# A change to a kernel

A Trainium2 kernel in raw Bass. Each change is traced through the code before it is run; then its result is given, and at the end why.

## The inputs

From the reference program:

~~~python
D_MODEL = 1024
BATCH = 1
SEQ = 2048
DEPTH = 1
MEM_LEN = 256
SB_HEADS = 4
SB_HEAD_DIM = 128
SB_WIDTH = SB_HEADS * SB_HEAD_DIM
Q_BLOCK = 128
POOL_WINDOWS = (2, 4, 8, 16)
POOL_GROUPS = 4
POOL_GROUP_DIM = 128
POOL_WIDTH = POOL_GROUPS * POOL_GROUP_DIM
LRU_BLOCKS = 8
LRU_BLOCK_DIM = 64
LRU_WIDTH = LRU_BLOCKS * LRU_BLOCK_DIM
CONV_WIDTH = 4
LRU_C = 8.0
XA_HEADS = 4
XA_HEAD_DIM = 128
XA_WIDTH = XA_HEADS * XA_HEAD_DIM
N_BRANCH = 4
BRANCH_WIDTH = 512
DN_ALPHA = (2 * DEPTH) ** 0.25
DN_BETA = (8 * DEPTH) ** -0.25
LN_EPS = 1e-5
SPLIT_SIZES = (SB_WIDTH, SB_WIDTH, SB_WIDTH, SB_WIDTH, POOL_WIDTH, POOL_WIDTH, LRU_WIDTH, LRU_WIDTH, XA_WIDTH, XA_WIDTH, N_BRANCH * D_MODEL)
IN_WIDTH = 10 * 512 + N_BRANCH * D_MODEL
kernel_name = 'hybrid_stickbreak_pool_rglru_memxattn'
_drawn_inputs = setup_inputs
def setup_inputs(seed: int = 0) -> dict:
    key = jax.random.key(seed)
    ks = jax.random.split(key, 20)
    f32 = jnp.float32
    nrm = lambda k, shape, fan_in, mult=1.0: jax.random.normal(k, shape, f32) * (fan_in ** -0.5) * mult
    x = jax.random.normal(ks[0], (BATCH, SEQ, D_MODEL), f32)
    mem = jax.random.normal(ks[1], (BATCH, MEM_LEN, D_MODEL), f32)
    w_in = nrm(ks[2], (DEPTH, D_MODEL, IN_WIDTH), D_MODEL)
    w_pool = nrm(ks[3], (DEPTH, POOL_GROUPS, POOL_GROUP_DIM, POOL_GROUP_DIM), POOL_GROUP_DIM)
    pool_scale = 1.0 + 0.02 * jax.random.normal(ks[4], (DEPTH, POOL_WIDTH), f32)
    conv_w = nrm(ks[5], (DEPTH, CONV_WIDTH, LRU_WIDTH), CONV_WIDTH)
    conv_b = 0.01 * jax.random.normal(ks[6], (DEPTH, LRU_WIDTH), f32)
    w_rg = nrm(ks[7], (DEPTH, LRU_BLOCKS, LRU_BLOCK_DIM, LRU_BLOCK_DIM), LRU_BLOCK_DIM)
    b_rg = 0.01 * jax.random.normal(ks[8], (DEPTH, LRU_WIDTH), f32)
    w_ig = nrm(ks[9], (DEPTH, LRU_BLOCKS, LRU_BLOCK_DIM, LRU_BLOCK_DIM), LRU_BLOCK_DIM)
    b_ig = 0.01 * jax.random.normal(ks[10], (DEPTH, LRU_WIDTH), f32)
    a_c = jax.random.uniform(ks[11], (DEPTH, LRU_WIDTH), f32, minval=0.9, maxval=0.999)
    sig = a_c ** (1.0 / LRU_C)
    lru_L = jnp.log(sig) - jnp.log1p(-sig)
    w_mem_kv = nrm(ks[12], (DEPTH, D_MODEL, 2 * XA_WIDTH), D_MODEL)
    w_branch = nrm(ks[13], (DEPTH, N_BRANCH, BRANCH_WIDTH, D_MODEL), BRANCH_WIDTH, DN_BETA)
    w_out = nrm(ks[14], (DEPTH, D_MODEL, D_MODEL), D_MODEL, DN_BETA)
    ln_g = 1.0 + 0.02 * jax.random.normal(ks[15], (DEPTH, D_MODEL), f32)
    ln_b = 0.02 * jax.random.normal(ks[16], (DEPTH, D_MODEL), f32)
    return {'x': x, 'mem': mem, 'w_in': w_in, 'w_pool': w_pool, 'pool_scale': pool_scale,
            'conv_w': conv_w, 'conv_b': conv_b, 'w_rg': w_rg, 'b_rg': b_rg, 'w_ig': w_ig, 'b_ig': b_ig,
            'lru_L': lru_L, 'w_mem_kv': w_mem_kv, 'w_branch': w_branch, 'w_out': w_out,
            'ln_g': ln_g, 'ln_b': ln_b}
def setup_inputs(seed=0):
    import zlib
    import numpy as np
    out = dict(_drawn_inputs(seed))
    spreads = {}
    factors = {'mem': 6.048,
     'pool_scale': 200.0,
     'conv_b': 200.0,
     'b_rg': 200.0,
     'b_ig': 200.0,
     'w_mem_kv': 5.701,
     'ln_g': 23.431,
     'ln_b': 23.421,
     'conv_w': 25.984,
     'w_rg': 64.0,
     'w_ig': 37.592,
     'lru_L': 44.536}
    for name, (base, spread) in spreads.items():
        noise = np.random.default_rng([zlib.crc32(name.encode()), seed]).standard_normal(out[name].shape)
        drawn = base * np.exp(spread * noise) if base else spread * noise
        out[name] = __import__('jax').numpy.asarray(drawn.astype(out[name].dtype))
    for name, factor in factors.items():
        out[name] = (out[name] * factor).astype(out[name].dtype)
    return out
~~~

## The kernel

This version passes the check below. Parts that the changes do not touch are left out, as marked.

~~~python
from contextlib import ExitStack
import concourse.bass as bass
from concourse import mybir
F32 = mybir.dt.float32
F32R = mybir.dt.float32r
ALU = mybir.AluOpType
ACT = mybir.ActivationFunctionType
AX_X = mybir.AxisListType.X
P = 128
SEQ = 2048
D = 1024
MEM = 256
HALVES = 2
T = SEQ // HALVES
C = 512
NC = T // C
KD = D // P
# ... lines 18 to 20 left out
FT = D // P
TB = T // P
SCALE = float(P) ** -0.5
LN_EPS = 1e-5
LRU_C = 8.0
ALPHA = 2.0 ** 0.25
ROWS_UP = 4.0
# ... lines 28 to 46 left out
NU = 14
PLAIN = {B11: (0, 0), B11 + 1: (2, 0), B21: (4, 0), B21 + 1: (6, 0), B22: (4, 1), B22 + 1: (6, 1)}
PLACE = (0, 1, 2, 3, 8, 9, 4, 5, 6, 7, 10, 11, 12, 13)
SUM_ORDER = ((T1, T1 + 1, T3, T2, T4, T3 + 1, T2 + 1, T4 + 1), (T3, T3 + 1, T1, T1 + 1, T2, T2 + 1, T4, T4 + 1))
HI_ORDER = ((0, 1, 2, 3, 4, 10, 6, 5, 11, 7, 8, 9, 12, 13), (4, 5, 0, 1, 10, 11, 2, 3, 6, 7, 8, 9, 12, 13))
LO_ORDER = ((0, 1, 2, 3, 4, 6, 5, 7, 10, 8, 9, 11, 12, 13), (4, 5, 0, 1, 2, 3, 6, 7, 8, 9, 10, 11, 12, 13))
# ... lines 53 to 59 stand in the diff
PROMPT = (4, 5, 8, 9)
def wait_if(engine, semaphore, count):
    if count > 0:
        engine.wait_ge(semaphore, count)
def steps_of(half):
    out = []
# ... lines 66 to 71 left out
STEPS = [steps_of(h) for h in range(HALVES)]
# ... lines 73 to 95 left out
    part = sum(share_of(half, t) for t in range(min(s + 1, NS[half] + TAIL)))
# ... lines 97 to 107 left out
def build(nc, xt, xrow, memt, w8, w4, wgate, wpool, prm, cst, ln_g, ln_b, out):
    with ExitStack() as ctx:
# ... lines 110 to 113 left out
        def sem(name):
            return ctx.enter_context(nc.semaphore(name))
        XBH = [at(f"XBH{b}", 8 * PLACE[b], [2, C], F32R) for b in range(NU)]
        XBL = [at(f"XBL{b}", 8 * PLACE[b] + 4, [2, C], F32R) for b in range(NU)]
        XBS = {b: at(f"XBS{b}", 8 * PLACE[b] + 4, [2, C]) for b in range(NU) if b not in PLAIN}
        RAW = [at(f"RAW{p}", 112 + 4 * p, [KD, P]) for p in range(2)]
        WH1, WHS, WH2 = at("WH1", 120, [KD, P], F32R), at("WHS", 124, [2 * KD, P], F32R), at("WH2", 132, [4, P], F32R)
        WL1, WLS, WL2 = at("WL1", 134, [KD, P], F32R), at("WLS", 138, [2 * KD, P], F32R), at("WL2", 146, [4, P], F32R)
        SR = at("SR", 138, [2 * KD, P])
        R = 148
        RC = R + 71.25
# ... lines 125 to 130 left out
        IDENT = at("IDENT", RC + 1, [P])
        NEVER = at("NEVER", RC + 1.5, [P])
        COUNT = at("COUNT", RC + 2, [len(WINDOWS), HALO])
        PRM = at("PRM", RC + 2.25, [KB, P_ALL])
# ... lines 135 to 138 left out
        SM2 = at("SM2", RC + 2.90625, [64])
        STATS = at("STATS", RC + 3.15625, [TB, 12])
        ST = [at(f"ST{i}", R + 4 * i, [T]) for i in range(3)]
        STL = [at(f"STL{i}", R + 4 * i, [T], F32R) for i in range(3)]
# ... lines 143 to 152 left out
        VC = at("VC", R + 68.0625, [BLOCKS, 2, P], F32R)
        GT = [ST[1], ST[2], ST[0], at("GT3", R + 28, [T])]
        YH = [at(f"YH{h}", R + k, [T], F32R) for h, k in enumerate((40, 32, 36, 44))]
        MB = [at(f"MB{i}", R + 60.25 + 4 * i, [T]) for i in range(2)]
        PS = [at(f"PS{i}", R + 32 + 4.0625 * i, [HALO + T]) for i in range(2)]
        PLH = at("PLH", R + 40.125, [T], F32R)
        PLL = at("PLL", R + 44.125, [T], F32R)
        PU = at("PU", R + 48.25, [HALO + T])
        PG = [at(f"PG{i}", R + 52.3125 + 4 * i, [T]) for i in range(2)]
        WPR = at("WPR", R, [HEADS, P])
        WPH = at("WPH", R + 2, [HEADS, P], F32R)
        WPL = at("WPL", R + 28, [HEADS, P], F32R)
# ... lines 165 to 167 left out
        XC = [at(f"XC{i}", R + 32 + 4 * i, [T]) for i in range(2)]
# ... lines 169 to 171 left out
        WGR = at("WGR", R + 68.25, [P])
        XQH = at("XQH", R + 32, [T], F32R)
        PR = [at(f"PR{c}", R + 36 + 4 * c, [C // P, MEM]) for c in range(NC)]
        PTH = [at(f"PTH{c}", R + k, [MEM // P, C], F32R) for c, k in enumerate((44, 60.25))]
        PTL = [at(f"PTL{c}", R + k, [MEM // P, C], F32R) for c, k in enumerate((0, 64.25))]
        XQL = at("XQL", R + 48, [T], F32R)
        XQR = at("XQR", R + 48, [T])
        AG = [at(f"AG{i}", R + 52 + 4 * i, [T]) for i in range(2)]
        KM = [at(f"KM{i}", R + 68.25 + i, [MEM], F32R) for i in range(2)]
        VM = [at(f"VM{i}", R + k, [MEM // P, P], F32R) for i, k in enumerate((70.25, 28))]
        WO = [[at(f"WO{i}H", 32 * i, [KD, C], F32R), at(f"WO{i}L", 32 * i + 16, [KD, C], F32R)] for i in range(2)]
        MERGED = at("MERGED", 64, [FT, T])
        MH = [at(f"MH{i}", 96 + 4 * i, [KD, P], F32R) for i in range(2)]
        ML = [at(f"ML{i}", 104 + 4 * i, [KD, P], F32R) for i in range(2)]
        LNG = at("LNG", R + 28, [D])
        LNB = at("LNB", R + 16, [D])
        RES = [at(f"RES{i}", R + k, [D]) for i, k in enumerate((20, 64.25, 24))]
        OR = [at(f"OR{i}", k, [KD, P]) for i, k in enumerate((112, 116, 120, 134, 124, 138, 128, 142))]
        XBE = {b: at(f"XBE{b}", R + k, [2, C]) for b, k in ((T3, 0), (T3 + 1, 12), (T1, 4), (T1 + 1, 8))}
        XRAW = [at(f"XRAW{j}", R + 32 + 8 * j, [2, T]) for j in range(KD // 2)]
        CRAW = at("CRAW", 96, [C_ALL])
        MW = at("MW", 32, [MEM_TILES, KD, P])
        MRAW = at("MRAW", R + 8, [KD, MEM])
        KMA = [at(f"KMA{i}", R + 24 + 4 * i, [HEADS, MEM], F32R) for i in range(2)]
        VMA = [at(f"VMA{i}", R + k, [HEADS, MEM // P, P], F32R) for i, k in enumerate((16, 64.25))]
        pk_q = nc.dram_tensor("pk_q", (HALVES, HEADS, P, T), F32).ap()
# ... lines 198 to 203 left out
        def bank(name, n=1):
            return ctx.enter_context(nc.psum_tensor(name, [P, n * C], F32))
        J = [bank(f"J{i}") for i in range(3)]
        ZZ, JX, AO = bank("ZZ", 2), bank("JX"), bank("AO", 2)
        Z0, Z1, ACC, OB = ZZ[:, 0:C], ZZ[:, C:2 * C], AO[:, 0:C], AO[:, C:2 * C]
        ZB, TB_ = [Z0, Z1], [JX, ACC]
        BR = [[Z0, Z1], [ACC, OB]]
        KBANK = [ACC, OB, JX, J[2]]
        ROWS = J + [JX, Z0, Z1, ACC, OB]
        w_raw, w_hi, s_raw = [sem(f"w_raw{i}") for i in range(2)], sem("w_hi"), sem("s_raw")
        a_lo, s_lo, t_lo = sem("a_lo"), sem("s_lo"), sem("t_lo")
        pr_done, cp_done, ad_done = sem("pr_done"), sem("cp_done"), sem("ad_done")
        x_in, t_raw, x_hi, x_lo = [sem(f"x_in{i}") for i in range(KD // 2)], sem("t_raw"), sem("x_hi"), sem("x_lo")
        big_raw = [sem(f"big_raw{k}") for k in range(FT)]
        c_in, c_made, exp_l, small = sem("c_in"), sem("c_made"), sem("exp_l"), sem("small")
        m_in, mw_first = [sem(f"m_in{i}") for i in range(4)], sem("mw_first")
        mv_first, mv_second = sem("mv_first"), sem("mv_second")
        mk_hi, mk_kept = sem("mk_hi"), sem("mk_kept")
        mk_done, mk_free, mv_done, mv_free = sem("mk_done"), sem("mk_free"), sem("mv_done"), sem("mv_free")
        q_kept, k_kept, y_kept = sem("q_kept"), sem("k_kept"), sem("y_kept")
        v_kept = [sem("v_hi_kept"), sem("v_lo_kept")]
        k_hi, k_lo, q_in, q_hi, q_lo = sem("k_hi"), sem("k_lo"), sem("q_in"), sem("q_hi"), sem("q_lo")
        k_in, v_in = [sem(f"k_in{i}") for i in range(2)], sem("v_in")
        y_back = sem("y_back")
        v_tr, v_hi, v_blk = sem("v_tr"), sem("v_hi"), sem("v_blk")
        z_done, z_masked, share_done = sem("z_done"), sem("z_masked"), sem("share_done")
        scan_done, w_done, ones_made = sem("scan_done"), sem("w_done"), sem("ones_made")
        wt_done, wt_hi, wt_lo, pv_done = sem("wt_done"), sem("wt_hi"), sem("wt_lo"), sem("pv_done")
        sig, sil, y_f, y_hi, y_lo = sem("sig"), sem("sil"), sem("y_f"), sem("y_hi"), sem("y_lo")
        b_raw, b_hi, b_lo = [sem(f"b_raw{i}") for i in range(2)], sem("b_hi"), sem("b_lo")
        branch_done, gate_sig, mu_done, merged = sem("branch_done"), sem("gate_sig"), sem("mu_done"), sem("merged")
        m_kept, mb_in, m_back = [sem(f"m_kept{i}") for i in range(2)], [sem(f"mb_in{i}") for i in range(2)], sem("m_back")
        pw_in, pw_hi, pw_lo = sem("pw_in"), sem("pw_hi"), sem("pw_lo")
        pl_f, pl_hi, pl_lo, mix_done = sem("pl_f"), sem("pl_hi"), sem("pl_lo"), sem("mix_done")
        gw_in, xc_act, xc_f = sem("gw_in"), sem("xc_act"), sem("xc_f")
        gates_done, l_sig, l_act = sem("gates_done"), sem("l_sig"), sem("l_act")
        r_in, i_in, l_in = sem("r_in"), sem("i_in"), sem("l_in")
        l_var, l_root, l_scan = sem("l_var"), sem("l_root"), sem("l_scan")
        km_back, vm_back, xq_hi, xq_lo = sem("km_back"), sem("vm_back"), sem("xq_hi"), sem("xq_lo")
        sc_done, pt_hi, mx_done, ex_done = sem("sc_done"), sem("pt_hi"), sem("mx_done"), sem("ex_done")
        nm_done, tr_done, pt_done, xo_done = sem("nm_done"), sem("tr_done"), sem("pt_done"), sem("xo_done")
# ... lines 245 to 254 stand in the diff
        S_END = [first_step(half, HEADS) for half in range(HALVES)]
        G_END = [first_group(half, HEADS) for half in range(HALVES)]
        def y_count(half, n, h=KB):
            return half * NB * KB * NC + (n * KB + h) * NC
        def f_count(half, n, f=FT):
            return (half * NB + n) * FT + f
        def add_count(half, n, f=FT):
# ... lines 262 to 294 left out
        def _(sp):
# ... lines 296 to 334 left out
            def load_v(half, h, i):
                n, k = first_group(half, h) + i, STEPS[half][BLOCKS * i][1]
                if i == 0:
                    for kept in v_kept:
                        sp.wait_ge(kept, 16 * (half * HEADS + h + 1))
                    if h == 0:
                        wait_if(sp, o_out[1], 16 * 3 * half)
# ... lines 342 to 412 left out
            def order_gates(half, h):
# ... lines 414 to 421 left out
                lower, upper = slice(0, P // 2), slice(P // 2, P)
# ... lines 423 to 495 left out
            def load_memory(i):
                s = slice(i * KD // 4, (i + 1) * KD // 4)
                sp.dma_start(MRAW[:, s], memt[:, s]).then_inc(m_in[i], 16)
            def load_first(part, made):
                s = slice(part * KD // 2, (part + 1) * KD // 2)
                sp.dma_start(MW[:, 0, s].rearrange("p k n -> p (k n)"), w8[0, :, part * D // 2:(part + 1) * D // 2]
# ... lines 502 to 515 left out
            for part, made in enumerate((mv_first, mv_second)):
                s = slice(part * KD // 2, (part + 1) * KD // 2)
                for k in range(HEADS, MEM_TILES):
                    sp.dma_start(MW[:, k, s].rearrange("p k n -> p (k n)"), w8[k, :, part * D // 2:(part + 1) * D // 2]
# ... lines 520 to 525 left out
            for i in range(2):
                sp.dma_start(km_keep[i], KMA[i][:].rearrange("p h m -> p (h m)").bitcast(F32)).then_inc(mk_kept, 16)
            def keep_memory_values():
                sp.wait_ge(mv_free, MEM // P)
                for i in range(2):
                    sp.dma_start(vm_keep[i], VMA[i][:].rearrange("p h m d -> p (h m d)").bitcast(F32)).then_inc(mk_kept, 16)
            def store_rows(half, t):
# ... lines 533 to 539 stand in the diff
                pair(g0)
                def first_keys():
                    sp.wait_ge(mk_kept, 64)
                    sp.wait_ge(x_lo, NU * (half + 1))
                    for i in range(2):
                        load_k(half, 0, i)
# ... lines 546 to 563 left out
                sp.dma_start(LNB[:], ln_b.rearrange("(o d) -> o d", o=1).partition_broadcast(P)).then_inc(ln_in, 16)
                def load_res(t):
                    r = half * TB + t
                    sp.dma_start(RES[t % 3][:], xrow[r * P:(r + 1) * P, :]).then_inc(xr_in[t % 3], 16)
# ... lines 568 to 572 left out
                if half + 1 < HALVES:
# ... lines 574 to 579 left out
                for t in range(TB - 2 if half + 1 < HALVES else TB):
                    if t == TB - 3 and half + 1 < HALVES:
                        for p in range(2):
                            load_w(g0 + PAIRS + 1, p)
                    store_rows(half, t)
                    if t + 3 < TB:
# ... lines 586 to 592 stand in the diff
                (wh, wl), (xh, xl) = w, x
                nc.tensor.matmul(to, wh, xh, start=first, stop=True, skip_group_check=True)
                nc.tensor.matmul(to, wh, xl, start=False, stop=True, skip_group_check=True)
                return nc.tensor.matmul(to, wl, xh, start=False, stop=True, skip_group_check=True)
            def block_product(to, w, w0, b, first, ks):
                for k in ks:
                    mm = pass3(to[:], (w[0][:, w0 + k, :], w[1][:, w0 + k, :]), (XBH[b][:, k, :], XBL[b][:, k, :]),
                               first and k == 0)
                return mm
            ONE, SUMMED, TWO = (WH1, WL1), (WHS, WLS), (WH2, WL2)
            def piece(g, i, ks=(0, 1)):
# ... lines 604 to 609 left out
                elif i == 0:
# ... lines 611 to 614 left out
                    if l == 0 and half:
                        pe.wait_ge(row_free, 2 * TB * (half - 1) + 11)
# ... lines 617 to 636 left out
                mm = block_product(to, w, w0 + i % 2 * 2, i, i in (0, 2, 4, 12), ks)
                if ks[-1] == 0:
                    return
                if i % 2:
                    mm.then_inc(pr_done, 1)
                if l < 2 * HEADS and l % 2 and i in (10, 12):
                    turn(g, 0 if i == 10 else 1)
            def turn(g, part):
# ... lines 645 to 650 left out
                for j in range(4):
                    mm = nc.tensor.transpose(c[:, j * P:(j + 1) * P], v[:, (4 * part + j) * P:(4 * part + j + 1) * P],
                                             IDENT[:])
                mm.then_inc(v_tr, 1)
# ... lines 655 to 659 left out
            for h in range(HEADS):
                pe.wait_ge(big_raw[h] if h else mw_first, 16)
                for k in range(KD):
                    if h == 0 and k % 2 == 0:
                        pe.wait_ge(m_in[k // 2], 16)
                    if h == 0 and k == KD // 2:
                        pe.wait_ge(big_raw[0], 16)
                    mm = nc.tensor.matmul(KBANK[h][:, 0:MEM], MW[:, h, k, :], MRAW[:, k, :], start=k == 0,
                                          stop=k == KD - 1)
                mm.then_inc(mk_done, 1)
            def memory_all_values(m, ks):
                to = BR[0][m][:].rearrange("p (h d) -> p h d", h=HEADS)
                for k in ks:
                    if m == 0 and k in (0, KD // 2):
                        pe.wait_ge(mv_second if k else mv_first, 16 * HEADS)
                    mm = nc.tensor.matmul(to, MRAW[:, k, m * P:(m + 1) * P], MW[:, HEADS:, k, :], start=k == 0,
                                          stop=k == KD - 1)
                if ks.stop == KD:
                    mm.then_inc(mv_done, 1)
            def scores(half, h, s):
# ... lines 680 to 682 left out
                if s == 0:
# ... lines 684 to 686 left out
                    wait_if(pe, row_free, 2 * TB * half)
# ... lines 688 to 690 left out
                q = slice(c * C + j * P, c * C + (j + 1) * P)
                pass3(ZB[gs % 2][:, 0:C - a], (QH[:, q], QL[:, q]), (KC[n % 2][:, 0, a:C], KC[n % 2][:, 1, a:C]), True
                      ).then_inc(z_done, 1)
            def turned(half, h, s):
# ... lines 695 to 699 left out
                for b in range(n // P):
                    w = REST[:, j, n - P * (b + 1):n - P * b]
                    mm = nc.tensor.transpose(TB_[gs % 2][:, b * P:(b + 1) * P], w, IDENT[:])
                mm.then_inc(wt_done, 1)
            def values(half, h, i):
# ... lines 705 to 711 left out
                for b in range(blocks):
                    q = P if diag and b == j + 1 else 0
                    mm = pass3(OB[:, j * P + q:j * P + HALF], (VC[:, BLOCKS - 1 - b, 0, :], VC[:, BLOCKS - 1 - b, 1, :]),
                               (WTH[:, gp % 2, b, q:HALF], WTL[:, gp % 2, b, q:HALF]), diag and j == 0 and b == 0)
                mm.then_inc(pv_done, 1)
# ... lines 717 to 732 left out
            def branch(half, n, i):
                for p in range(2):
# ... lines 735 to 737 left out
                    for k in range(KB):
                        if f == 0:
                            pe.wait_ge(y_lo, (half * NB + n) * KB + k + 1)
                        for m, (w, y) in enumerate(((BH, YH), (BH, YL), (BL, YH))):
                            for c in range(NC):
                                mm = nc.tensor.matmul(BR[p][c][:], w[p][:, k, :], y[k][:, c * C:(c + 1) * C],
                                                      start=(k == 0 and m == 0), stop=(k == KB - 1 and m == 2))
                    mm.then_inc(branch_done, 1)
# ... lines 746 to 753 left out
            def mixing(half, h):
# ... lines 755 to 758 left out
                for c in range(NC):
                    s = slice(c * C, (c + 1) * C)
                    mm = pass3([Z0, Z1][c][:], (WPH[:, h, :], WPL[:, h, :]), (PLH[:, s], PLL[:, s]), True)
                mm.then_inc(mix_done, 1)
            def gates(half, h):
# ... lines 764 to 769 left out
                for c in range(NC):
                    for b in range(2):
                        rows = slice(b * P // 2, (b + 1) * P // 2)
                        mm = nc.tensor.matmul(BR[b][c][:], WGR[rows, :], XC[h % 2][rows, c * C:(c + 1) * C], start=True,
                                              stop=True)
                        if c:
                            mm.then_inc(gates_done, 1)
            def memory_scores(half, h):
# ... lines 778 to 783 left out
                for c in range(NC):
                    if c:
                        wait_if(pe, y_f, y_count(half, 3, h))
                    for t in range(C // P):
                        q = slice(c * C + t * P, c * C + (t + 1) * P)
                        to = BR[c][t // 2][:, (t % 2) * MEM:(t % 2 + 1) * MEM]
                        mm = pass3(to, (XQH[:, q], XQL[:, q]), (KM[0][:], KM[1][:]), True)
                        if t % 2:
                            mm.then_inc(sc_done, 1)
            def memory_turned(half, h):
                hh = half * HEADS + h
                for c in range(NC):
                    pe.wait_ge(nm_done, 4 * (NC * hh + c + 1))
                    for m in range(MEM // P):
                        for t in range(C // P):
                            mm = nc.tensor.transpose(BR[c][m][:, t * P:(t + 1) * P], PR[c][:, t, m * P:(m + 1) * P],
                                                     IDENT[:])
                        mm.then_inc(tr_done, 1)
            def memory_values(half, h):
# ... lines 803 to 805 left out
                for c in range(NC):
                    for m in range(MEM // P):
                        mm = pass3(BR[1][c][:], (VM[0][:, m, :], VM[1][:, m, :]), (PTH[c][:, m, :], PTL[c][:, m, :]), m == 0)
                    mm.then_inc(xo_done, 1)
            for half in range(HALVES):
                g0 = half * PAIRS
                pair(g0, {} if half else {2: lambda: memory_all_values(0, range(2)),
                                          4: lambda: (memory_all_values(0, range(2, KD)), memory_all_values(1, range(KD)),
# ... lines 814 to 829 left out
                def part_of(t, part, ks):
                    to = ROWS[(2 * t + part) % 8]
                    for k in ks:
                        mm = pass3(to[:], (MH[t % 2][:, k, :], ML[t % 2][:, k, :]), (WO[part][0][:, k, :],
                                                                                   WO[part][1][:, k, :]), k == 0)
                    return mm
                for t in range(TB - 2):
                    r = half * 2 * TB + 2 * t
                    if t == 0:
# ... lines 839 to 841 left out
                        for part in range(2):
                            pe.wait_ge(wo_dve, half * 6 + 4 * part + 2)
                            part_of(0, part, range(6))
                        pe.wait_ge(mt_lod, half * 3 + 2)
                        for part in range(2):
                            part_of(0, part, (6, 7)).then_inc(row_done, 1)
                        continue
                    if t == 1:
                        pe.wait_ge(mt_lod, half * 3 + 3)
                    else:
                        pe.wait_ge(mt_lop, half * 6 + t - 1)
                    for part in range(2):
                        if t == 2:
                            pe.wait_ge(mu_done, f_count(half, NB - 1))
# ... lines 856 to 867 stand in the diff
                act.add_instruction(mybir.InstLoadActFuncSet(
                    name=nc.get_next_instruction_name(), engine=mybir.EngineType.Activation,
                    act_func_set_id=number))
            def first_tile(g):
                if g > GLAST:
                    return
# ... lines 874 to 876 left out
            def sums_of(g, second):
                act.wait_ge(s_raw, 4 * g + (4 if second else 2))
                wait_if(act, pr_done, PRODUCTS * (g - 1) + (6 if second else 4))
                k = slice(8, 16) if second else slice(0, 8)
# ... lines 881 to 986 left out
            def split_keys(g):
# ... lines 988 to 991 left out
                elif half and h:
                    act.wait_ge(o_ready, TB * half)
# ... lines 994 to 1003 left out
            def unit_hi(half, u):
                raw, hi, lo = unit(half, u)
# ... lines 1006 to 1011 left out
                if u in PLAIN:
# ... lines 1013 to 1017 left out
                    else:
                        act.wait_ge(row_done, 2 * TB * half - (2 if u in (B11, B11 + 1) else 0))
                elif half:
                    if u in (T3, T3 + 1):
                        act.wait_ge(mt_lop, 6 * half)
                    elif u not in (T4, T4 + 1):
                        act.wait_ge(row_done, 2 * TB * half - (2 if u in (T1, T1 + 1) else 0))
                nc.scalar.copy(hi, raw).then_inc(x_hi, 1)
# ... lines 1026 to 1050 left out
            def shares(half, h, s):
# ... lines 1052 to 1061 left out
                if h == 0 and s < 2:
                    wait_if(act, o_ready, TB * half)
# ... lines 1064 to 1072 left out
            def load_queries(half, h):
                act.wait_ge(q_kept, 16 * (half * HEADS + h + 1))
                wait_if(act, z_done, first_step(half, h))
                if h == 0:
                    act.wait_ge(x_lo, NU * (half + 1))
                    act.wait_ge(mk_kept, 64)
                    wait_if(act, o_out[2], 16 * 2 * half)
                act.dma_start(QR[:], pk_q[half, h]).then_inc(q_in, 16)
            def split_queries(half, h):
                act.wait_ge(q_in, 16 * (half * HEADS + h + 1))
                if h == 0:
                    wait_if(act, o_out[0], 16 * 3 * half)
# ... lines 1085 to 1128 left out
            def split_out(half, k):
                act.wait_ge(big_raw[k], 16 * (half + (2 if k < HEADS else 1)))
                act.wait_ge(pr_done, PRODUCTS * PAIRS * (half + 1))
                nc.scalar.copy(WO[k // 4][0][:, :, (k % 4) * P:(k % 4 + 1) * P], OR[k][:]).then_inc(wo_hi, 1)
# ... lines 1133 to 1254 left out
            for half in range(HALVES):
# ... lines 1256 to 1301 left out
                def split_rows(t, ks):
# ... lines 1303 to 1306 left out
                    if t >= 2:
                        act.wait_ge(row_done, 2 * (half * TB + t - 1))
                    nc.scalar.copy(MH[t % 2][:, ks, :], MERGED[:, ks, t * P:(t + 1) * P]).then_inc(mt_hi, 1)
                def deviation(half, t):
                    act.wait_ge(var_done, half * TB + t + 1)
                    ln = LN[t % 2]
                    nc.scalar.activation(ln[:, L_STD:L_STD + 1], ln[:, L_VAR:L_VAR + 1], ACT.Sqrt).then_inc(std_done, 1)
                def scale_last():
                    act.wait_ge(inv_done, HALVES * TB)
                    t = TB - 1
                    upper = RES[t % 3][:, LAST:D]
                    nc.scalar.mul(upper, upper, LN[t % 2][:, L_INV:L_INV + 1]).then_inc(scaled, 1)
# ... lines 1319 to 1343 left out
        def _(dve):
            chain = [0]
            def link(ins):
                chain[0] += 1
                ins.then_inc(small, 1)
                dve.wait_ge(small, chain[0])
            V_ = nc.vector
            def unit_lo(half, u):
                raw, hi, lo = unit(half, u)
                dve.wait_ge(x_hi, NU * half + HI_ORDER[half].index(u) + 1)
                if u not in PLAIN:
# ... lines 1355 to 1359 left out
                    elif half and u not in (T4, T4 + 1):
                        dve.wait_ge(row_done, 2 * TB * half - (2 if u in (T1, T1 + 1) else 0))
                V_.tensor_tensor(lo, raw, hi.bitcast(F32), ALU.subtract).then_inc(x_lo, 1)
            def x_sum(half, u):
# ... lines 1364 to 1369 left out
                if half:
# ... lines 1371 to 1374 left out
                    else:
                        dve.wait_ge(row_done, 2 * TB * half)
# ... lines 1377 to 1383 left out
            def summed(g, j):
# ... lines 1385 to 1390 left out
                V_.tensor_tensor(d, bank[:], d, ALU.add).then_inc(ad_done, 1)
            def turned(g, part):
# ... lines 1393 to 1396 left out
                hi, lo = places(g // PAIRS, STL)[2], places(g // PAIRS, STL)[1]
# ... lines 1398 to 1443 left out
            def silu(half, n, h, raw):
                dve.wait_ge(sig, (half * NB + n) * KB + h + 1)
                y = Y[h if n else 2 + h % 2][:]
                V_.scalar_tensor_tensor(y, y, 1.0, raw, ALU.add, ALU.mult).then_inc(sil, 1)
# ... lines 1448 to 1451 left out
            def first_sums(second):
                a11, a12, a21, a22 = RAW[0][:, 0:4], RAW[0][:, 4:8], RAW[1][:, 0:4], RAW[1][:, 4:8]
                if not second:
                    dve.wait_ge(w_raw[1], 16)
                    V_.tensor_tensor(SR[:, 0:4], a21, a22, ALU.add).then_inc(s_raw, 1)
# ... lines 1457 to 1485 left out
            L = PRM[:, :, P_NSP]
# ... lines 1487 to 1489 left out
            def decay_rates():
# ... lines 1491 to 1498 left out
                for k in range(17, 0, -2):
                    link(V_.tensor_tensor(acc, acc, u, ALU.mult))
                    link(V_.tensor_scalar(acc, acc, 1.0 / k, None, ALU.add))
                link(V_.tensor_tensor(acc, acc, t, ALU.mult))
                link(V_.tensor_scalar(acc, acc, -2.0 * LRU_C, None, ALU.mult))
                link(V_.tensor_scalar(e, L, 0.0, LRU_C, ALU.min, ALU.mult))
                link(V_.tensor_tensor(PRM[:, :, P_NSP], acc, e, ALU.add))
                link(V_.tensor_scalar(PRM[:, :, P_NSPH], PRM[:, :, P_NSP], 0.5, None, ALU.mult))
                link(V_.tensor_scalar(PRM[:, :, P_BR:P_BI + 1], PRM[:, :, P_BR:P_BI + 1], 0.5, None, ALU.mult))
                link(V_.memset(HSTATE[:], 0.0))
            def masked(half, h, s):
# ... lines 1510 to 1513 left out
                V_.tensor_tensor(z, z, NEVER[:], ALU.add).then_inc(z_masked, 1)
            def remainder(half, h, s):
# ... lines 1516 to 1522 left out
                V_.tensor_tensor_scan(REST[:, j, 0:n + 1], KEEP[:, gs % 2, 0:n + 1], ZB[gs % 2][:, 0:1].broadcast_to([P, n + 1]),
                                      1.0 if diag else REST[:, j, before:before + 1], ALU.mult, ALU.bypass
                                      ).then_inc(scan_done, 1)
            def turned_lo(half, h, s):
                gs = first_step(half, h) + s
                c, k, j, a, diag, end = STEPS[half][s]
                n, p, q = j + 1 if diag else BLOCKS, gs // 2 % 2, slice(j % 2 * P, (j % 2 + 1) * P)
                if h == 0 and s < 2:
                    wait_if(dve, o_out[1], 16 * 3 * half)
# ... lines 1532 to 1535 left out
            def output(half, h, c):
# ... lines 1537 to 1539 left out
                V_.tensor_tensor(y, OB[:], y, ALU.mult).then_inc(y_f, 1)
            def rest_queries(half, h):
                dve.wait_ge(q_hi, half * HEADS + h + 1)
                V_.scalar_tensor_tensor(QL[:], QR[:], SCALE, QH[:].bitcast(F32), ALU.mult, ALU.subtract
# ... lines 1544 to 1568 left out
            def gated(half, n, f):
# ... lines 1570 to 1573 left out
                for c in range(NC):
                    s = slice(c * C, (c + 1) * C)
                    to = GT[f % 4][:, s] if n else MB[f % 2][:, s]
                    mm = V_.scalar_tensor_tensor(to, GT[f % 4][:, s], 1.0, BR[f % 2][c][:], ALU.add, ALU.mult)
                mm.then_inc(mu_done, 1)
            def add(half, n, f):
# ... lines 1580 to 1585 left out
                V_.tensor_tensor(to, MB[f % 2][:], GT[f % 4][:], ALU.add).then_inc(merged, 1)
# ... lines 1587 to 1590 left out
            def merge(half, n, after={}):
# ... lines 1592 to 1602 left out
                for i in range(2, 4):
                    for f in (2 * i - 4, 2 * i - 3):
                        gated(half, n, f)
                        add(half, n, f)
                    pair(g0 + i)
                if n < NB - 1:
                    for f in range(4, 8):
                        gated(half, n, f)
                        add(half, n, f)
# ... lines 1612 to 1620 left out
                add(half, n, 6)
                rest_rows(half, 0, slice(0, 6), 1)
                rest_out(half, 7)
                gated(half, n, 7)
                add(half, n, 7)
            def rest_out(half, k):
                s = slice((k % 4) * P, (k % 4 + 1) * P)
                hi, lo = (w[:, :, s] for w in WO[k // 4])
                dve.wait_ge(wo_hi, FT * half + k + 1)
                V_.tensor_tensor(lo, OR[k][:], hi.bitcast(F32), ALU.subtract).then_inc(wo_dve, 1)
            def windows(half, h, levels):
                hh, g = half * HEADS + h, half * PAIRS + POOL0 + h
                if 0 in levels:
                    dve.wait_ge(ad_done, 4 * g + 2)
                    if half:
                        link(V_.tensor_copy(PU[:, 0:HALO], PHALO[:, h, :]))
                    else:
                        if h == 0:
                            link(V_.memset(PU[:, 0:HALO], 0.0))
                        link(V_.tensor_copy(PHALO[:, h, :], PU[:, T:]))
                    wait_if(dve, pl_lo, hh)
                for m in levels:
                    if m <= h:
                        cur, nxt, lo, sh = PS[(m + 1) % 2] if m else PU, PS[m % 2], (2 << m) - 1, 1 << m
                        link(V_.tensor_tensor(nxt[:, lo:], cur[:, lo:], cur[:, lo - sh:HALO + T - sh], ALU.add))
            def differences(half, h):
                cur, dst = PS[h % 2], PS[POOL_OUT[h]]
                if half == 0:
                    link(V_.tensor_tensor(SM2[:, 0:HALO], cur[:, HALO:2 * HALO], COUNT[:, h, :], ALU.mult))
                    link(V_.tensor_tensor(dst[:, HALO:2 * HALO], SM2[:, 0:HALO], PU[:, HALO:2 * HALO], ALU.subtract))
                a = 2 * HALO if half == 0 else HALO
                V_.scalar_tensor_tensor(dst[:, a:], cur[:, a:], 1.0 / WINDOWS[h], PU[:, a:], ALU.mult,
                                        ALU.subtract).then_inc(pl_f, 1)
            def mixed(half, h):
                dve.wait_ge(mix_done, half * HEADS + h + 1)
                dve.wait_ge(sil, (half * NB + 1) * KB + h + 1)
                for c in range(NC):
                    y = Y[h][:, c * C:(c + 1) * C]
                    V_.scalar_tensor_tensor(y, [Z0, Z1][c][:], PRM[:, h, P_SCALE:P_SCALE + 1], y, ALU.mult, ALU.mult
                                            ).then_inc(y_f, 1)
            def convolve(half, h):
                xc, LU = XC[h % 2], LU_[h % 2]
                dve.wait_ge(xc_act, 3 * (half * HEADS + h) + 3)
                for j in range(1, TAPS):
# ... lines 1665 to 1668 left out
                    mm = V_.scalar_tensor_tensor(xc[:] if last else ZZ[:], LU[:, 1 + j:1 + j + T], PRM[:, h, j:j + 1], ZZ[:],
                                                 ALU.mult, ALU.add)
                    if not last:
                        link(mm)
                mm.then_inc(xc_f, 1)
            def variance(half, h):
# ... lines 1675 to 1677 left out
                V_.scalar_tensor_tensor(r, r, 1.0, AO[:], ALU.add, ALU.mult).then_inc(l_var, 1)
            def input_gate(half, h):
# ... lines 1680 to 1682 left out
                V_.scalar_tensor_tensor(LI[h][:], LI[h][:], 1.0, XC[h % 2][:], ALU.add, ALU.mult).then_inc(l_in, 1)
            def recur(half, h):
# ... lines 1685 to 1688 left out
                link(V_.scalar_tensor_tensor(r, r, 0.5 * ROOT_DOWN, LI[h][:], ALU.mult, ALU.mult))
                link(V_.tensor_copy(SM2[:, 0:1], HSTATE[:, h:h + 1]))
                link(V_.tensor_tensor_scan(LT[:], LA[:], r, SM2[:, 0:1], ALU.mult, ALU.add))
                V_.tensor_copy(HSTATE[:, h:h + 1], LT[:, T - 1:T]).then_inc(l_scan, 1)
                dve.wait_ge(l_scan, hh + 1)
            def recurred(half, h):
                dve.wait_ge(sil, (half * NB + 2) * KB + h + 1)
                for c in range(NC):
                    s = slice(c * C, (c + 1) * C)
                    V_.tensor_tensor(Y[h][:, s], LT[:, s], Y[h][:, s], ALU.mult).then_inc(y_f, 1)
# ... lines 1699 to 1707 left out
            def memory_norm(half, h):
                hh = half * HEADS + h
                for c in range(NC):
                    m = 16 * c
                    dve.wait_ge(ex_done, 4 * (NC * hh + c + 1))
                    link(V_.reciprocal(SM[:, m + 12:m + 16], SM[:, m + 8:m + 12]))
                    for t in range(C // P):
                        V_.tensor_scalar(PR[c][:, t, :], PR[c][:, t, :], SM[:, m + 12 + t:m + 13 + t], None,
                                         ALU.mult).then_inc(nm_done, 1)
            def memory_queries(half, h):
                dve.wait_ge(xq_hi, half * HEADS + h + 1)
                V_.scalar_tensor_tensor(XQL[:], XQR[:], SCALE, XQH[:].bitcast(F32), ALU.mult, ALU.subtract
# ... lines 1720 to 1730 left out
            def memory_output(half, h):
                hh = half * HEADS + h
                for c in range(NC):
# ... lines 1734 to 1736 left out
                    V_.tensor_tensor(y, BR[1][c][:], y, ALU.mult).then_inc(y_f, 1)
            def rest_rows(half, t, ks, count):
# ... lines 1739 to 1741 left out
                V_.tensor_tensor(ML[t][:, ks, :], MERGED[:, ks, t * P:(t + 1) * P], MH[t][:, ks, :].bitcast(F32),
                                 ALU.subtract).then_inc(mt_lod, 1)
            def residual(half, t, part):
                n, s = half * 2 * TB + row_number(t, part) + 1, slice(part * C, (part + 1) * C)
                dve.wait_ge(xr_in[t % 3], 16 * (half * (3, 3, 2)[t % 3] + t // 3 + 1))
                dve.wait_ge(row_done, n)
                V_.scalar_tensor_tensor(RES[t % 3][:, s], RES[t % 3][:, s], ROWS_UP * ALPHA, ROWS[(2 * t + part) % 8][:],
                                        ALU.mult, ALU.add).then_inc(row_free, 1)
                dve.wait_ge(row_free, n)
                V_.bn_stats(STATS[:, t, 6 * part:6 * part + 6], RES[t % 3][:, s]).then_inc(stat_done, 1)
            def spread(half, t):
                ln = LN[t % 2]
                dve.wait_ge(stat_done, half * 2 * TB + row_number(t, 1) + 1)
                link(V_.bn_aggr(ln[:, L_MEAN:L_VAR + 1], STATS[:, t, :].rearrange("p (c k) -> p c k", c=2)))
                V_.tensor_scalar(ln[:, L_VAR:L_VAR + 1], ln[:, L_VAR:L_VAR + 1], ROWS_UP ** 2 * LN_EPS, None, ALU.add
                                 ).then_inc(var_done, 1)
            def centred(half, t):
                ln = LN[t % 2]
                dve.wait_ge(ln_in, 32 * (half + 1))
                link(V_.scalar_tensor_tensor(RES[t % 3][:], RES[t % 3][:], ln[:, L_MEAN:L_MEAN + 1], LNG[:],
# ... lines 1762 to 1773 stand in the diff
                    unit_lo(half, 6)
                    unit_lo(half, 7)
                    for u in SUM_ORDER[half][6:]:
                        x_sum(half, u)
                    pair(g0, {1: lambda: [unit_lo(half, u) for u in (8, 9)],
                              5: lambda: [unit_lo(half, u) for u in (10, 11, 12, 13)],
                              13: lambda: (residual(half - 1, TB - 2, 1), spread(half - 1, TB - 2),
                                           centred(half - 1, TB - 2), normed(half - 1, TB - 2))})
                    pair(g0 + 1, {3: lambda: (residual(half - 1, TB - 1, 1), spread(half - 1, TB - 1)),
                                  10: lambda: centred(half - 1, TB - 1), 12: lambda: normed(half - 1, TB - 1)})
# ... lines 1784 to 1832 left out
                rest_rows(half, 0, slice(6, 8), 2)
                rest_rows(half, 1, slice(0, 8), 3)
                for t in range(TB - 2):
                    for part in range(2):
                        residual(half, t, part)
                    spread(half, t)
                    centred(half, t)
                    normed(half, t)
                    if t in (3, 4, 5) and half + 1 < HALVES:
                        for e in range(2):
                            x_sum(half + 1, (T3, T1, T2)[t - 3] + e)
                if half + 1 < HALVES:
                    for u in (4, 5, 0, 1, 2, 3):
                        unit_lo(half + 1, u)
# ... lines 1847 to 1857 stand in the diff
            def rest_of_first(g, parts=(0, 1)):
                pool.wait_ge(w_hi, 4 * g + 1)
                pool.wait_ge(a_lo, g)
                k = slice(parts[0] * 4, parts[-1] * 4 + 4)
                low = G_.tensor_tensor(WL1[:, k, :], RAW[0][:, k, :], WH1[:, k, :].bitcast(F32), ALU.subtract)
                if parts[-1]:
                    low.then_inc(a_lo, 1)
            def sum_raw(g, j):
                a11, a12, a21, a22 = RAW[0][:, 0:4], RAW[0][:, 4:8], RAW[1][:, 0:4], RAW[1][:, 4:8]
                a, b, op = ((a21, a22, ALU.add), (SR[:, 0:4], a11, ALU.subtract), (a12, SR[:, 4:8], ALU.subtract),
# ... lines 1868 to 1872 left out
            def rest_of_sums(g, second, parts=(0, 1)):
# ... lines 1874 to 1876 left out
                for part in parts:
                    k = slice(8 * second + 4 * part, 8 * second + 4 * part + 4)
# ... lines 1879 to 1917 left out
            def weights(half, h, s):
# ... lines 1919 to 1924 left out
                G_.tensor_tensor(w, w, SHARE[gs % 2][:, 0:n], ALU.mult).then_inc(w_done, 1)
# ... lines 1926 to 1940 left out
            def add(half, f):
# ... lines 1942 to 1944 left out
                G_.tensor_tensor(MERGED[:, f, :], MB[f % 2][:], GT[f % 4][:], ALU.add).then_inc(merged, 1)
            def merge(half, n, after={}):
# ... lines 1947 to 1962 left out
                if n == NB - 1:
                    add(half, 4)
                rest_b(half, n, 7)
                if n == NB - 1:
                    rest_out(half, 3)
                    add(half, 5)
# ... lines 1969 to 1974 left out
            def rest_out(half, k):
                s = slice((k % 4) * P, (k % 4 + 1) * P)
                hi, lo = (w[:, :, s] for w in WO[k // 4])
                pool.wait_ge(wo_hi, FT * half + k + 1)
                G_.tensor_tensor(lo, OR[k][:], hi.bitcast(F32), ALU.subtract).then_inc(wo_pool, 1)
            def rest_rows(half, t):
                pool.wait_ge(mt_hi, half * (TB + 1) + t + 2)
                G_.tensor_tensor(ML[t % 2][:], MERGED[:, :, t * P:(t + 1) * P], MH[t % 2][:].bitcast(F32),
                                 ALU.subtract).then_inc(mt_lop, 1)
            def finish_last():
                pool.wait_ge(scaled, 1)
                r = RES[(TB - 1) % 3][:, LAST:D]
                G_.tensor_tensor(r, r, LNB[:, LAST:D], ALU.add).then_inc(o_rest, 1)
            for half in range(HALVES):
# ... lines 1989 to 2003 left out
                for t in range(2, TB):
                    rest_rows(half, t)
                    if half + 1 == HALVES:
# ... lines 2007 to 2018 left out
                if half + 1 == HALVES:
# ... lines 2020 to 2022 left out
def kernel(**inputs):
# ... lines 2024 to 2028 left out
    w_in = _tiles(np, a["w_in"][0], D, a["w_in"].shape[2])
# ... lines 2030 to 2035 left out
    w8 = np.concatenate([_tiles(np, a["w_mem_kv"][0], D, 2 * HEADS * P), w_in[order],
                         _tiles(np, a["w_out"][0], D, D)])
    w4 = np.concatenate([_tiles(np, a["w_branch"][0, n], KB * P, D) for n in range(NB)])
    xt = x.reshape(HALVES, T, KD, P).transpose(0, 3, 2, 1)
    memt = a["mem"][0].reshape(MEM, KD, P).transpose(2, 1, 0)
# ... lines 2041 to 2063 left out
    out = nc.dram_tensor("out", (SEQ, D), F32, kind="ExternalOutput").ap()
    build(nc, *args, out)
    r = run_bass_kernel_spmd(nc, [arrays], core_ids=[0])
    return r.results[0]["out"].reshape(1, SEQ, D)
~~~

## The check

Each version is built for the chip and then run in the instruction-level simulator with its race detector on. The run must end, and the outputs must be finite and agree with the reference within bounds. A version can fail by a data race, a semaphore race, a deadlock, NaN or inf, wrong values, a read of memory that it has not written, or a refusal by the build. The simulator fills memory that was never written with NaN and refuses most reads of bytes that still belong to an earlier tile.

## Change 1, to the kernel above

~~~diff
--- before.py
+++ after.py
@@ -53,7 +53,7 @@
 BLOCKS = C // P
 HALF = C // 2
 KEPT = 4
-LAST = 768
+LAST, QUARTER = 896, D // 4
 TURN, TAIL = 3, 5
 LEAD = ((4, 4, 4, 4), (4, 2, 2, 2))
 AHEAD, BESIDE = 6, 3
@@ -245,10 +245,11 @@
         wo_hi = sem("wo_hi")
         wo_dve, wo_pool = sem("wo_dve"), sem("wo_pool")
         mt_hi, mt_lod, mt_lop = sem("mt_hi"), sem("mt_lod"), sem("mt_lop")
-        row_done, row_free, stat_done = sem("row_done"), sem("row_free"), sem("stat_done")
+        row_part, row_done, row_free, stat_done = sem("row_part"), sem("row_done"), sem("row_free"), sem("stat_done")
         xr_in, ln_in, var_done, std_done = [sem(f"xr_in{i}") for i in range(3)], sem("ln_in"), sem("var_done"), sem("std_done")
         inv_done, scaled, o_ready, o_rest = sem("inv_done"), sem("scaled"), sem("o_ready"), sem("o_rest")
         o_out = [sem(f"o_out{i}") for i in range(3)]
+        LAST_STATS = SM2[:, 0:24]
         LN = [SM2[:, 32 + 8 * i:40 + 8 * i] for i in range(2)]
         L_MEAN, L_VAR, L_STD, L_INV = 0, 1, 2, 3
         GLAST = HALVES * PAIRS - 1
@@ -533,7 +534,11 @@
                 r = half * TB + t
                 sp.wait_ge(o_ready, r + 1)
                 if r == HALVES * TB - 1:
+                    sp.dma_start(out[r * P:(r + 1) * P, 0:C], RES[t % 3][:, 0:C]).then_inc(o_out[t % 3], 16)
+                    sp.wait_ge(o_ready, r + 2)
                     sp.wait_ge(o_rest, 1)
+                    sp.dma_start(out[r * P:(r + 1) * P, C:D], RES[t % 3][:, C:D]).then_inc(o_out[t % 3], 16)
+                    return
                 sp.dma_start(out[r * P:(r + 1) * P, :], RES[t % 3][:]).then_inc(o_out[t % 3], 16)
             for half in range(HALVES):
                 g0 = half * PAIRS
@@ -586,7 +591,7 @@
                         sp.wait_ge(o_out[t % 3], 16 * (half * (3, 3, 2)[t % 3] + t // 3 + 1))
                         load_res(t + 3)
             for s in range(3):
-                sp.wait_ge(o_out[s], 16 * HALVES * (3, 3, 2)[s])
+                sp.wait_ge(o_out[s], 16 * (HALVES * (3, 3, 2)[s] + (s == (TB - 1) % 3)))
         @block.tensor
         def _(pe):
             def pass3(to, w, x, first):
@@ -856,12 +861,22 @@
                         if t >= 4:
                             pe.wait_ge(row_free, r + part - 7)
                         part_of(t, part, range(KD)).then_inc(row_done, 1)
+                def last_quarter(e):
+                    s, (hi, lo) = slice(e * QUARTER, (e + 1) * QUARTER), WO[1]
+                    for k in range(KD):
+                        mm = pass3(ROWS[(2 * TB - 1) % 8][:, s], (MH[(TB - 1) % 2][:, k, :], ML[(TB - 1) % 2][:, k, :]),
+                                   (hi[:, k, s], lo[:, k, s]), k == 0)
+                    return mm
                 for part in range(2):
                     for t in (TB - 2, TB - 1):
                         if part == 0:
                             pe.wait_ge(mt_lop, half * 6 + t - 1)
                         pe.wait_ge(row_free, half * 2 * TB + 2 * t + part - 7)
-                        part_of(t, part, range(KD)).then_inc(row_done, 1)
+                        if half + 1 == HALVES and part and t == TB - 1:
+                            last_quarter(0).then_inc(row_part, 1)
+                            last_quarter(1).then_inc(row_done, 1)
+                        else:
+                            part_of(t, part, range(KD)).then_inc(row_done, 1)
         @block.scalar
         def _(act):
             def table(number):
@@ -1762,12 +1777,11 @@
                                              ALU.subtract, ALU.mult))
             def normed(half, t):
                 r, ln = half * TB + t, LN[t % 2]
-                n = LAST if r == HALVES * TB - 1 else D
                 dve.wait_ge(std_done, r + 1)
                 V_.reciprocal(ln[:, L_INV:L_INV + 1], ln[:, L_STD:L_STD + 1]).then_inc(inv_done, 1)
                 dve.wait_ge(inv_done, r + 1)
-                V_.scalar_tensor_tensor(RES[t % 3][:, 0:n], RES[t % 3][:, 0:n], ln[:, L_INV:L_INV + 1], LNB[:, 0:n],
-                                        ALU.mult, ALU.add).then_inc(o_ready, 1)
+                V_.scalar_tensor_tensor(RES[t % 3][:], RES[t % 3][:], ln[:, L_INV:L_INV + 1], LNB[:], ALU.mult, ALU.add
+                                        ).then_inc(o_ready, 1)
             for half in range(HALVES):
                 g0 = half * PAIRS
                 if half:
@@ -1847,11 +1861,33 @@
                 residual(half, TB - 2, 0)
                 residual(half, TB - 1, 0)
                 if half + 1 == HALVES:
-                    for t in (TB - 2, TB - 1):
-                        residual(half, t, 1)
-                        spread(half, t)
-                        centred(half, t)
-                        normed(half, t)
+                    t = TB - 2
+                    residual(half, t, 1)
+                    spread(half, t)
+                    centred(half, t)
+                    normed(half, t)
+                    t, r, ln = TB - 1, HALVES * TB - 1, LN[(TB - 1) % 2]
+                    for e in range(2):
+                        link(V_.bn_stats(LAST_STATS[:, 6 * e:6 * e + 6], RES[t % 3][:, e * QUARTER:(e + 1) * QUARTER]))
+                    for e in range(2):
+                        if e:
+                            dve.wait_ge(row_done, HALVES * 2 * TB)
+                        else:
+                            dve.wait_ge(row_part, 1)
+                        s = slice(C + e * QUARTER, C + (e + 1) * QUARTER)
+                        link(V_.scalar_tensor_tensor(RES[t % 3][:, s], RES[t % 3][:, s], ROWS_UP * ALPHA,
+                                                     ROWS[(2 * t + 1) % 8][:, e * QUARTER:(e + 1) * QUARTER], ALU.mult, ALU.add))
+                        link(V_.bn_stats(LAST_STATS[:, 12 + 6 * e:18 + 6 * e], RES[t % 3][:, s]))
+                    link(V_.bn_aggr(ln[:, L_MEAN:L_VAR + 1], LAST_STATS.rearrange("p (c k) -> p c k", c=4)))
+                    V_.tensor_scalar(ln[:, L_VAR:L_VAR + 1], ln[:, L_VAR:L_VAR + 1], ROWS_UP ** 2 * LN_EPS, None, ALU.add
+                                     ).then_inc(var_done, 1)
+                    centred(half, t)
+                    dve.wait_ge(std_done, r + 1)
+                    V_.reciprocal(ln[:, L_INV:L_INV + 1], ln[:, L_STD:L_STD + 1]).then_inc(inv_done, 1)
+                    dve.wait_ge(inv_done, r + 1)
+                    for s in (slice(0, C), slice(C, LAST)):
+                        V_.scalar_tensor_tensor(RES[t % 3][:, s], RES[t % 3][:, s], ln[:, L_INV:L_INV + 1], LNB[:, s],
+                                                ALU.mult, ALU.add).then_inc(o_ready, 1)
         @block.gpsimd
         def _(pool):
             G_ = nc.gpsimd
~~~

### Trace

1. The hunks in diff order:
   - Constants: `LAST` goes from 768 to 896, and `QUARTER = 256` is new.
   - Semaphores and views: `row_part` is added, and `LAST_STATS = SM2[:, 0:24]`.
   - `store_rows`: for row tile 15 the store becomes two DMAs, columns 0:512 after `o_ready` r+1, and 512:1024 after `o_ready` r+2 and `o_rest`.
   - Final sync wait: one more 16 on `o_out[(TB - 1) % 3]`.
   - TensorE: the last part is split by `last_quarter(0)` and `last_quarter(1)` into one PSUM bank, signalling `row_part` and then `row_done`.
   - `normed` loses its `n`.
   - VectorE tail: the last tile is written out by hand, with four quarter statistics and two final writes.

2. `LAST` and the columns. The ScalarE `scale_last` works on `RES[t % 3][:, LAST:D]`, now 896:1024, and GpSimd's `finish_last` adds `LNB` over the same range. The VectorE tail writes `slice(0, C)` = 0:512 and `slice(C, LAST)` = 512:896. The three ranges tile 0:1024 with no overlap. ScalarE waits `inv_done` 16. The reciprocal that raises it follows `centred`, whose quoted write to `RES` is under `link`, and `link` waits for completion. The ranges close.

3. `normed` without `n`. Is it still called for r = 15? The tail calls it for `TB - 2` only, and the loop before covers t = 0..5. In half 0, t = 7 is r = 7, which used the full width already. Closed.

4. `o_ready` counts. Rows 0..14 give 15 increments. The tail adds two, reaching 16 and 17. The sync engine waits r + 1 = 16 for columns 0:512, which the first tail write has completed by then. It then waits r + 2 = 17 and `o_rest` 1 before sending 512:1024. Each increment comes from VectorE in order. Closed.

5. `o_out` totals. With t % 3 over t = 0..7, slots 0, 1 and 2 get 3, 3 and 2 stores per half. Row 15 uses slot 7 % 3 = 1. The final wait on slot 1 is 16 * (2 * 3 + 1) = 112, and the stores give 5 * 16 + 2 * 16 = 112. The two DMAs share a semaphore, but only the full total is waited on after them. Closed.

6. `LAST_STATS` bytes. `SM2` has 64 columns. `LN` takes 32:40 and 40:48, and `LAST_STATS` takes 0:24. The printed earlier users, `SM2[:, 0:HALO]` and `SM2[:, 0:1]` in `recur`, run on VectorE under `link`, so they finished long before. Quarters 0 and 1 write 0:6 and 6:12, and quarters 2 and 3 write 12:18 and 18:24. All 24 columns are written before `bn_aggr` reads them as c = 4, and each quarter has 256 elements, so the equal weights hold. Each is linked. Closed.

7. First two quarters of the row. They read `RES[1][:, 0:256]` and `[:, 256:512]`, written by `residual(half, TB - 1, 0)`, which waits `row_free` after its write. The order is settled, since the wait stands on the same engine.

8. TensorE counts. `row_done` for half 1: 16 from half 0, then 12 for t = 0..5, then (6,0), (7,0), (6,1) and finally `last_quarter(1)`, reaching 32. The tail waits `HALVES * 2 * TB` = 32. `row_part` is raised once and waited at 1. `pe.wait_ge(row_free, ...)` for part 1, t = 7 is 16 + 14 + 1 - 7 = 24, meaning rows 0..7 of this half are evacuated, the earlier user of the bank (t = 3, part 1) included. The last row's second part no longer raises `row_free` or `stat_done`. The printed waits on them need less: `spread(half, TB - 2)` needs the count through (6,1). No deadlock appears here.

9. The bank of the split. `ROWS = J + [JX, Z0, Z1, ACC, OB]` and `(2 * TB - 1) % 8` = 15 % 8 = 7, so the bank is `OB` = `AO[:, 512:1024]`. `C` is 512 fp32, or 2048 bytes, one whole bank. `last_quarter(0)` writes columns 0:256 and `last_quarter(1)` writes 256:512 of this same bank, both on all 128 partitions.

10. Does the second quarter's `start` harm the first quarter's sums? `pass3(..., k == 0)` sets the first flag at k = 0, which clears the written bits of the whole bank but not the data. Quarter 0 is complete by then (8 k-tiles of 3 matmuls), and nothing accumulates there later. The values remain right.

11. What orders VectorE's read of quarter 0 against TensorE's writes of quarter 1? VectorE at e = 0 runs `dve.wait_ge(row_part, 1)` and then reads `ROWS[(2 * t + 1) % 8][:, 0:256]`, which is `OB` again. `row_part` rises when the last matmul of `last_quarter(0)` completes. On TensorE the next statement is `last_quarter(1).then_inc(row_done, 1)`, with no wait between. Its 24 matmuls of 256 columns go out at once, while VectorE reads the same bank in all four quadrants.

12. Could anything hold TensorE back or delay VectorE? TensorE has no wait on `small`, the only semaphore which VectorE's read raises. VectorE waits `row_done` 32 only at e = 1, after the e = 0 read. If VectorE is late, still busy with tile 6, the read may fall after quarter 1 by timing, but no semaphore makes that so. The Trainium skill's PSUM page says that two engines touching one bank in one quadrant at once collide even at disjoint columns, that the hardware does not arbitrate, and that guarding has to go by bank and quadrant, not address. The column split gives no protection.

13. Does other printed code share a bank in this way? `residual` waits `row_done` for a whole bank, and `memory_scores` signals after both of the matmul groups (t and t + 1) that fill one bank. The split in `last_quarter` is new in letting VectorE read half a bank while the other half is still to be written.

14. Operand legality: `bn_stats` and `scalar_tensor_tensor` take one PSUM input at most, and matmul outputs of 256 columns stay inside the bank. Nothing here stops the build.

15. Weighing: steps 2 to 8 and 10 close, and the values would be right. Step 11 leaves a VectorE read and a TensorE write to bank `OB` with no ordering on any schedule. The forecast is a race report on that PSUM bank; the residual doubt is whether the detector judges by bank or by bytes.

Verdict before the run: it fails with a data race (chance of passing: 17 in 100).

### Result

The version failed with a data race.

~~~text
PsumBankConflict: PSUM bank conflict (core 0): DVE READ(AO) and the earlier PE WRITE(AO) both use PSUM bank 7, partitions 0-31, and nothing orders them: the earlier instruction is PE instruction #10872 and engine DVE is only synchronized with PE instructions through #10848.
Prior Instruction I-14411 :  PE Matmult out=[dt.float32@AO_set+768:[[1024, 128], [1, 256]]] in=[dt.float32r@WO1H_187_set+3840:[[4096, 128], [1, 256]], dt.float32r@ML1_193_set+896:[[1024, 128], [1, 128]]] start_tensor_calc=False stop_tensor_calc=True tile_size=(128, 128) tile_position=(0, 0)  update:S[row_done]++1
Current Instruction I-22804 : DVE TensorScalarPtr wait:S[row_part]>=1 out=[dt.float32@RES1_197_set+512:[[1024, 128], [1, 256]]] in=[dt.float32@RES1_197_set+512:[[1024, 128], [1, 256]], 4.756828460010884, dt.float32@AO_set+512:[[1024, 128], [1, 256]]] op0=AluOpType.mult reverse0=False op1=AluOpType.add reverse1=False apply_transpose=False is_tensor_scalar_addr=False is_scalar_tensor_tensor=True is_tensor_tensor_scan=False negate_second_output=False  update:S[small]++1
~~~

## Trying a fix

Step 11 found it. The DVE read AO_set+512 waits on `row_part`, PE #10848; the PE write AO_set+768, #10872, ends the 24 matmuls of `last_quarter(1)`. Both are bank 7. The second quarter needs another bank; `ROWS[0]` is free once `row_free` is 25, preserving the overlap.

~~~diff
--- before.py
+++ after.py
@@ -865,5 +865,5 @@
                     s, (hi, lo) = slice(e * QUARTER, (e + 1) * QUARTER), WO[1]
                     for k in range(KD):
-                        mm = pass3(ROWS[(2 * TB - 1) % 8][:, s], (MH[(TB - 1) % 2][:, k, :], ML[(TB - 1) % 2][:, k, :]),
+                        mm = pass3(ROWS[(2 * TB - 1 + e) % 8][:, 0:QUARTER], (MH[(TB - 1) % 2][:, k, :], ML[(TB - 1) % 2][:, k, :]),
                                    (hi[:, k, s], lo[:, k, s]), k == 0)
                     return mm
@@ -875,4 +875,5 @@
                         if half + 1 == HALVES and part and t == TB - 1:
                             last_quarter(0).then_inc(row_part, 1)
+                            pe.wait_ge(row_free, half * 2 * TB + 2 * t + part - 6)
                             last_quarter(1).then_inc(row_done, 1)
                         else:
@@ -1877,5 +1878,5 @@
                         s = slice(C + e * QUARTER, C + (e + 1) * QUARTER)
                         link(V_.scalar_tensor_tensor(RES[t % 3][:, s], RES[t % 3][:, s], ROWS_UP * ALPHA,
-                                                     ROWS[(2 * t + 1) % 8][:, e * QUARTER:(e + 1) * QUARTER], ALU.mult, ALU.add))
+                                                     ROWS[(2 * t + 1 + e) % 8][:, 0:QUARTER], ALU.mult, ALU.add))
                         link(V_.bn_stats(LAST_STATS[:, 12 + 6 * e:18 + 6 * e], RES[t % 3][:, s]))
                     link(V_.bn_aggr(ln[:, L_MEAN:L_VAR + 1], LAST_STATS.rearrange("p (c k) -> p c k", c=4)))
~~~

Quarter 0 stays in `OB`; quarter 1 goes to `J[0]`, so the early read shares no bank with a later write. `J[0]` last held tile 4, part 0, whose `residual` raises `row_free` to 16 + 9 = 25. TensorE waits for that count, and VectorE reaches it without needing the last row, so no deadlock arises. No memory or semaphore is added. The remaining risk is a hidden fault in the hand-written tail, whose counts recount correctly. Chance of passing: 90 in 100.

The patched version passed the check.

The run confirms that the conflict on bank 7 is gone and that the rest of the hand-written tail passes; the patched version was not run on a chip. The patch cures the fault. VectorE's first read can still overlap TensorE's second quarter, now in different banks. It gives up no part of the change; the second quarter only waits for one more `residual`. The printed lines show no other place to mend. No run took out the new wait alone.

## Why change 1 failed

The rule is that of the Trainium skill's PSUM page: two engines on one bank and quadrant at once collide even at disjoint columns, the hardware does not arbitrate, and colliding reads mostly return wrong data. A chip would therefore be exposed to harm whenever the accesses overlap (not run). Before the change, `part_of` signalled after its last write to the bank, and `residual` waited for that signal.

The trace in hindsight. Step 11 decided it, and step 12 rightly found no semaphore holding TensorE back. The recounts of steps 5, 8 and 9 hold. The message settles the doubt left in step 15, whether the detector judges by bank or by bytes: it reports the bank for column ranges that do not overlap. Steps 6 and 8 lean partly on printed users, since other lines are left out; the patched version keeps `LAST_STATS` and those counts, and it passed.

To carry over. When one PSUM bank's row is split so that a reader starts on the first part early, check that no later matmul writes the same bank and quadrant unordered with that read; disjoint columns do not help. The same holds for any two of TensorE, VectorE and ScalarE on one bank and quadrant, two reads included. If the later part moves to another bank, check the wait for that bank's previous reader.
